# A change to a kernel

A Trainium2 kernel in raw Bass for eight cores. Each change is traced through the code before it is run; then its result is given, and at the end why.

## The inputs

From the reference program:

~~~python
D_MODEL = 1024
BATCH = 1
SEQ = 1024
DEPTH = 1
CHUNK = 64
PLE_DIM = 256
RET_HEADS = 4
RET_QK_DIM = 64
RET_V_DIM = 128
RET_ROT_BASE = 10000.0
ATT_Q_HEADS = 8
ATT_KV_HEADS = 2
ATT_HEAD_DIM = 64
WINDOW = 128
WINDOW_CHUNKS = WINDOW // CHUNK
ROPE_THETA = 500000.0
ROPE_DIM = ATT_HEAD_DIM // 4
D_FF = 2816
CONV_WIDTH = 3
LN_EPS = 1e-5
RMS_EPS = 1e-6
NEG_INF = -1e30
ALPHA = (2.0 * DEPTH) ** 0.25
BETA = (8.0 * DEPTH) ** -0.25
RET_Q_W = RET_HEADS * RET_QK_DIM
RET_V_W = RET_HEADS * RET_V_DIM
ATT_Q_W = ATT_Q_HEADS * ATT_HEAD_DIM
ATT_KV_W = ATT_KV_HEADS * ATT_HEAD_DIM
IN_WIDTHS = (RET_Q_W, RET_Q_W, RET_V_W, RET_V_W, ATT_Q_W, ATT_KV_W, ATT_KV_W)
IN_SCALES = (1.0, 1.0, BETA, 1.0, 1.0, 1.0, BETA)
IN_SPLITS = tuple(int(s) for s in np.cumsum(IN_WIDTHS)[:-1])
IN_COLS = sum(IN_WIDTHS)
MIX_WIDTH = RET_V_W + ATT_Q_W
kernel_name = "hybrid_retention_swa_sink_layer"
_drawn_inputs = setup_inputs
def setup_inputs(seed: int = 0) -> dict:
    key = jax.random.key(seed)
    ks = jax.random.split(key, 16)
    def nrm(k, shape, scale):
        return jax.random.normal(k, shape, jnp.float32) * scale
    x = nrm(ks[0], (BATCH, SEQ, D_MODEL), 1.0)
    p = nrm(ks[1], (DEPTH, BATCH, SEQ, PLE_DIM), 1.0)
    positions = (jax.random.randint(ks[2], (BATCH, 1), 0, 4096, jnp.int32)
                 + jnp.arange(SEQ, dtype=jnp.int32)[None, :])
    col_scale = jnp.concatenate([jnp.full((w,), s, jnp.float32) for w, s in zip(IN_WIDTHS, IN_SCALES)])
    w_in = nrm(ks[3], (DEPTH, D_MODEL, IN_COLS), D_MODEL ** -0.5) * col_scale
    w_out = nrm(ks[4], (DEPTH, MIX_WIDTH, D_MODEL), MIX_WIDTH ** -0.5 * BETA)
    attn_sinks = nrm(ks[5], (DEPTH, ATT_Q_HEADS), 0.5)
    ln1_g = 1.0 + nrm(ks[6], (DEPTH, D_MODEL), 0.02)
    ln1_b = nrm(ks[7], (DEPTH, D_MODEL), 0.02)
    w_up = nrm(ks[8], (DEPTH, D_MODEL, 2 * D_FF), D_MODEL ** -0.5)
    conv_w = nrm(ks[9], (DEPTH, CONV_WIDTH, 2 * D_FF), CONV_WIDTH ** -0.5)
    conv_b = nrm(ks[10], (DEPTH, 2 * D_FF), 0.02)
    w_down = nrm(ks[11], (DEPTH, D_FF, D_MODEL), D_FF ** -0.5 * BETA)
    ln2_g = 1.0 + nrm(ks[12], (DEPTH, D_MODEL), 0.02)
    ln2_b = nrm(ks[13], (DEPTH, D_MODEL), 0.02)
    w_ple_gate = nrm(ks[14], (DEPTH, D_MODEL, D_MODEL), D_MODEL ** -0.5)
    w_ple_proj = nrm(ks[15], (DEPTH, PLE_DIM, D_MODEL), PLE_DIM ** -0.5)
    return {"x": x, "p": p, "positions": positions, "w_in": w_in, "w_out": w_out,
            "attn_sinks": attn_sinks, "ln1_g": ln1_g, "ln1_b": ln1_b, "w_up": w_up,
            "conv_w": conv_w, "conv_b": conv_b, "w_down": w_down, "ln2_g": ln2_g,
            "ln2_b": ln2_b, "w_ple_gate": w_ple_gate, "w_ple_proj": w_ple_proj}
def setup_inputs(seed=0):
    import zlib
    import numpy as np
    out = dict(_drawn_inputs(seed))
    spreads = {}
    factors = {'attn_sinks': 8.0,
     'ln1_g': 2.9,
     'ln1_b': 3.079,
     'conv_b': 7.234,
     'ln2_g': 3.214,
     'ln2_b': 3.055}
    for name, (base, spread) in spreads.items():
        noise = np.random.default_rng([zlib.crc32(name.encode()), seed]).standard_normal(out[name].shape)
        drawn = base * np.exp(spread * noise) if base else spread * noise
        out[name] = __import__('jax').numpy.asarray(drawn.astype(out[name].dtype))
    for name, factor in factors.items():
        out[name] = (out[name] * factor).astype(out[name].dtype)
    return out
~~~

## The kernel

This version passes the check below. Parts that the changes do not touch are left out, as marked.

~~~python
import itertools
import numpy as np
import concourse.bass as bass
from concourse import mybir
from contextlib import ExitStack
P = 128
CORES = 8
TOKENS = 1024
MODEL = 1024
NK = MODEL // P
CHUNK = 64
RET_HEADS, RET_QK, RET_V = 4, 64, 128
PAIRS = RET_HEADS // 2
Q_HEADS, KV_HEADS, HEAD = 8, 2, 64
GROUP = Q_HEADS // KV_HEADS
FF = 2816
NF = FF // P
ROPE_DIM = HEAD // 4
HALF_R, HALF_A = RET_QK // 2, ROPE_DIM // 2
ALPHA = 2.0 ** 0.25
LN_EPS, RMS_EPS = 1e-5, 1e-6
HALO = 2
QW = P + HALO
WIN = 2 * P
Q0 = WIN - QW
PRE_T = TOKENS // P - 2
W = 512
MASKED = -1e30
WARM_UP = 8
ANGLE_MAGIC = 1.5 * 2.0 ** 23
TWO_PI = (6.28125, 1.9340515136718750e-3, 1.2551362e-6)
PI_BELOW = 3.1415925
EXCHANGE = [(d + HALF_A) % ROPE_DIM if d < ROPE_DIM else d for d in range(32)]
A_FREQ_R, A_FREQ_A, A_FREQ_PRE = 0, 1, 2
A_END = A_FREQ_PRE + HALF_R
B_QDEC = 0
B_KDEC = B_QDEC + PAIRS * QW
B_KDEC_PRE = B_KDEC + RET_HEADS
B_SDEC = B_KDEC_PRE + PRE_T * RET_HEADS
B_IDENT = B_SDEC + PAIRS
B_DECAY = B_IDENT + P
B_DECAY_H = B_DECAY + RET_HEADS * P
B_END = B_DECAY_H + RET_HEADS * HALO
C_PREV_MASK, C_HALO_KEEP = 0, 1
S_SINK, S_SINK_H, S_LN1 = 2, 6, 8
S_END = S_LN1 + 2 * NK
UNIT = 2048
SLOTS = 14
PREVIOUS = ["xT0", "xT1", "xT2", "x0", "x1", "x2"]
OTHERS = ["xw", "rk_hi", "x0_hi", "x1_hi", "x2_hi", "kx"]
GATES = 4
UNITS = ["rk", "xw", "rk_hi", "akv", "rq", "aq0", "aq1", "rg0", "rg1", "rv0", "rv1", "xT0", "xT1", "xT2", "x0", "x0_hi",
         "x1", "x1_hi", "x2", "x2_hi", "kx", "out3", "out0", "out1", "out2"]
LEAD = ["rk", "akv"]
LEAD_CUTS = (0, 1, 2, 4, 6, NK)
SLOT = {"akv": 0, "rq": 1, "aq0": 2, "aq1": 3, "rg0": 4, "rg1": 5, "xT0": 6, "xT1": 7, "rk": 8, "rv0": 9, "rv1": 10,
        "rk_hi": 11, "xw": 12, "xT2": 13, "x0": 0, "x1": 1, "x2": 2, "x0_hi": 3, "x1_hi": 4, "x2_hi": 5, "kx": 6, "out3": 7,
        "out0": 8, "out1": 11, "out2": 13}
TURNS = [0, 3, 1, 4, 2, 5, 6, 9, 10, 8]
GATE_HI = [12, 7, 13, 11]
# ... lines 61 to 63 left out
GATE_PARTS = 4
GATE_FROM = 4
# ... lines 66 to 69 left out
    SLOT[_u] = _ring.pop(0)
# ... lines 71 to 73 left out
SHARED = [u for u in UNITS if u not in PREVIOUS + OTHERS + LEAD] + ["ple"]
def build(nc, lead, xw, x_units, w_units, cst_a_in, cst_q_in, cst_b_in, small_in, pos_in, conv_in, ln2, pT_in, out):
    fp32, f32r = mybir.dt.float32, mybir.dt.float32r
    ALU, ACT, AX = mybir.AluOpType, mybir.ActivationFunctionType, mybir.AxisListType
    ctx = ExitStack()
    with ctx:
        offsets = {}
        place = {"next": nc.sbuf_base + (-nc.sbuf_base) % 64}
        def sb(name, shape, dt=fp32):
            t = nc.alloc_sbuf_tensor_at(name, [P] + list(shape), dt, offset=place["next"])
            offsets[t.name] = place["next"]
            size = 4 * int(np.prod(shape))
            place["next"] += size + (-size) % 32
            assert place["next"] <= nc.sbuf_top, name
            return t
        def over(name, first, shape, dt=fp32):
            return nc.alloc_sbuf_tensor_at(name, [P] + list(shape), dt, offset=offsets[first.name])
        def sem(name):
            return ctx.enter_context(nc.semaphore(name))
        slots = [sb(f"slot{j}", [UNIT]) for j in range(SLOTS)]
        parts = [over(f"part{j}", slots[j], [UNIT], f32r) for j in range(SLOTS)]
        rk_hi, rk_lo = parts[SLOT["rk_hi"]][:, :], parts[SLOT["rk"]][:, :]
        xT = slots[SLOT["xw"]][:, :].rearrange("p (k t) -> p k t", k=NK)
        cst_a, cst_b = sb("cst_a", [A_END]), sb("cst_b", [B_END])
        small = sb("small", [S_END])
# ... lines 99 to 101 left out
        minus_half, eps_rms, eps_ln = sb("minus_half", [1]), sb("eps_rms", [1]), sb("eps_ln", [1])
        res, res_sq = sb("res", [NK, QW]), sb("res_sq", [NK, QW])
        mixT, hT = sb("mixT", [NK, QW]), sb("hT", [NK, QW])
        rstd1, bias_h, halo = sb("rstd1", [QW]), sb("bias_h", [NK]), sb("halo", [NK, HALO])
        newton = sb("newton", [QW])
        pT = sb("pT", [2, P])
        ple_w = over("ple_w", res, [UNIT])
        assert offsets[res.name] + 4 * UNIT <= offsets[mixT.name]
        x_hi = [over("x_hi0", res, [UNIT], f32r), over("x_hi1", mixT, [UNIT], f32r)]
        first_half = place["next"]
        xT2_hi = sb("xT2_hi", [UNIT], f32r)
        tall_hi = {"xT0": x_hi[0][:, :], "xT1": x_hi[1][:, :], "xT2": xT2_hi[:, :]}
        flat_hi = {f"x{j}": parts[SLOT[f"x{j}_hi"]][:, :] for j in range(3)}
        N_TRIG = 2 * WIN + PRE_T * HALF_R
        posi, pos = sb("posi", [WIN + PRE_T], mybir.dt.int32), sb("pos", [WIN + PRE_T])
# ... lines 117 to 127 left out
        k_pre = sb("k_pre", [PRE_T, RET_HEADS * RET_QK])
        k_hi = over("k_hi", rk_raw, [PRE_T, RET_HEADS * RET_QK], f32r)
        assert offsets[rk_raw.name] + 4 * PRE_T * RET_HEADS * RET_QK <= offsets[rkT.name]
        k_lo = over("k_lo", k_pre, [PRE_T, RET_HEADS * RET_QK], f32r)
        w_sums, w_sum, x_sum = over("w_sums", rq_rot, [4, NK]), over("w_sum", sin, [NK]), over("x_sum", by_sin, [QW])
        kx = slots[SLOT["kx"]][:, :].rearrange("p (k c) -> p k c", k=NK)
        hg = over("hg", k_pre, [NK, QW + 1])
        state_o = sb("state_o", [PAIRS, RET_V])
        k_prev = sb("k_prev", [RET_HEADS * RET_QK])
        score, score_h = sb("score", [RET_HEADS, P]), sb("score_h", [RET_HEADS, HALO])
        probs, probs_h = sb("probs", [2, 4, P]), sb("probs_h", [KV_HEADS, P])
        u0, u_shift = over("u0", probs, [2, QW]), over("u_shift", probs_h, [2])
        probsT, probsT_h = sb("probsT", [2, 4, P]), sb("probsT_h", [KV_HEADS, GROUP * HALO])
        stat = sb("stat", [3, 6, 4])
        y_sq, y_normed, y_rstd = sb("y_sq", [2, 2 * QW]), sb("y_normed", [2, 2 * QW]), sb("y_rstd", [2, 2 * QW])
        k_tables = over("k_tables", y_sq, [2, PRE_T, RET_HEADS, HALF_R])
        assert offsets[y_sq.name] + 4 * 2 * PRE_T * RET_HEADS * HALF_R <= place["next"]
        cos_k, sin_k = k_tables[:, 0, :, :, :], k_tables[:, 1, :, :, :]
        swapped = over("swapped", probs, [2 * WIN + PAIRS * QW])
        rk_sw, rq_sw = swapped[:, 0:2 * WIN], swapped[:, 2 * WIN:2 * WIN + PAIRS * QW]
        place["end"], place["next"] = place["next"], first_half
        conv_ab, g_ff = sb("conv_ab", [2, 2, P]), sb("g_ff", [2, P])
        g_hi, g_lo = sb("g_hi", [4, P], f32r), sb("g_lo", [4, P], f32r)
        down_hi, down_lo = sb("down_hi", [3, MODEL], f32r), sb("down_lo", [3, MODEL], f32r)
        gains = sb("gains", [2, MODEL])
        bn, mean = sb("bn", [2, 6]), sb("mean", [2])
        var2, rstd2 = sb("var2", [1]), sb("rstd2", [1])
        centred, h2 = sb("centred", [MODEL]), sb("h2", [MODEL])
        h2T_hi, h2T_lo = sb("h2T_hi", [NK, P], f32r), sb("h2T_lo", [NK, P], f32r)
        sig, o = sb("sig", [MODEL]), sb("o", [MODEL])
        assert max(place["next"], place["end"]) <= nc.sbuf_top
        gate_hi = [parts[j][:, :] for j in GATE_HI]
        ident = cst_b[:, B_IDENT:B_DECAY]
        decayT = cst_b[:, B_DECAY:B_DECAY_H].rearrange("p (h i) -> p h i", h=RET_HEADS)
        decayT_h = cst_b[:, B_DECAY_H:B_END].rearrange("p (h i) -> p h i", h=RET_HEADS)
        q_decay = cst_b[:, B_QDEC:B_KDEC].rearrange("p (n i) -> p n i", n=PAIRS)
        k_decay = cst_b[:, B_KDEC:B_KDEC_PRE]
        k_decay_pre = cst_b[:, B_KDEC_PRE:B_SDEC].rearrange("p (t h) -> p t h", t=PRE_T)
        state_decay = cst_b[:, B_SDEC:B_IDENT]
        prev_mask, halo_keep = small[:, C_PREV_MASK:C_PREV_MASK + 1], small[:, C_HALO_KEEP:C_HALO_KEEP + 1]
        sink, sink_h = small[:, S_SINK:S_SINK_H], small[0:GROUP * HALO, S_SINK_H:S_LN1]
        ln1_g, ln1_b = small[:, S_LN1:S_LN1 + NK], small[:, S_LN1 + NK:S_END]
        trig_r = (cos[:, 0:WIN], sin[:, 0:WIN])
        trig_a = (cos[:, WIN:2 * WIN], sin[:, WIN:2 * WIN])
        trig_pre = tuple(t[:, 2 * WIN:N_TRIG].rearrange("p (t f) -> p t f", t=PRE_T) for t in (cos, sin))
        banks = [ctx.enter_context(nc.psum_tensor(f"bank{j}", [P, W], fp32)) for j in range(8)]
        def bank(j):
            return banks[j][:, :]
        U_BANK, D_BANK, T_BANK, GATE_BANK = ((6, 7), (0, 2)), (3, 1), (6, 7, 1, 2), (0, 3, 6)
        OUT_BANK, GROUPS = (0, 7, 6), (slice(0, 3), slice(3, 6), slice(6, NK))
        Z_TILES = (slice(0, 2), slice(2, 5), slice(5, NK))
        Z_LAST = Z_TILES[-1]
        PIECES = (slice(0, W), slice(W, 2 * W - P), slice(2 * W - P, 2 * W))
        def before(u):
            return next((v for v in reversed(UNITS[:UNITS.index(u)]) if SLOT[v] == SLOT[u]), None)
        landed = {u: sum(SLOT[v] == SLOT[u] and v not in OTHERS + LEAD for v in UNITS[:n + 1])
                  for n, u in enumerate(UNITS)}
        def unit(u, shape, buffer=slots):
            t = buffer[SLOT[u]][:, :]
            return t.rearrange("p (a b) -> p a b", a=shape[0]) if len(shape) == 2 else \
                t.rearrange("p (a b c) -> p a b c", a=shape[0], b=shape[1])
        unit_in = [sem(f"unit_in{j}") for j in range(SLOTS)]
        lead_in = {u: [sem(f"{u}_in{j}") for j in range(len(LEAD_CUTS) - 1)] for u in ("rk", "xw", "akv")}
        cst_a_s, cst_q_s, cst_b_s, pos_s, small_s, conv_s, pT_s, gains_s = (
            sem(n) for n in ("cst_a", "cst_q", "cst_b", "pos", "small", "conv", "pT", "gains"))
        out_s = sem("out")
        filled, alpha_s = sem("filled"), sem("alpha")
        angle_s, sine_s = sem("angle"), sem("sine")
        proj_rk, proj_ak, proj_rq, proj_aq, proj_v, proj_rg = (
            sem("proj_" + n) for n in ("rk", "ak", "rq", "aq", "v", "rg"))
        raw_rk, raw_ak, raw_rq, raw_aq = (sem("raw_" + n) for n in ("rk", "ak", "rq", "aq"))
        swap_rk, swap_rq = sem("swap_rk"), sem("swap_rq")
        rot_rk, rot_ak, rot_rq, rot_aq = (sem("rot_" + n) for n in ("rk", "ak", "rq", "aq"))
        v_s, v_even_s, silu_s = sem("v"), sem("v_even"), sem("silu")
        rk_hi_s, rk_lo_s, xT_lo_s, x_lo_s, x_hi_s = (
            sem(n) for n in ("rk_hi", "rk_lo", "xT_lo", "x_lo", "x_hi"))
        pre_proj, pre_read, pre_rot, k_hi_s, k_lo_s = (sem(n) for n in ("pre_proj", "pre_read", "pre_rot", "k_hi", "k_lo"))
        kprev_T, kprev_s = sem("kprev_T"), sem("kprev")
        r_score, r_decayed = sem("r_score"), sem("r_decayed")
        a_score, a_max, a_rest, a_exp, a_prob, a_pT, a_pT_s, a_y, a_mix = (
            sem("a_" + n) for n in ("score", "max", "rest", "exp", "prob", "pT", "pT_s", "y", "mix"))
        kx_done, kx_s, own_done, own_s, st_done, st_s = (
            sem(n) for n in ("kx_done", "kx", "own_done", "own", "st_done", "st"))
        r_y, r_sq, r_ms, r_rstd, r_mix = (sem("r_" + n) for n in ("y", "sq", "ms", "rstd", "mix"))
        o_done, r_added = sem("o_done"), sem("r_added")
        l_weights, l_mean, l_x, l_sq, l_var, l_rstd, l_z, l_h, l_halo = (
            sem("l_" + n) for n in ("weights", "mean", "x", "sq", "var", "rstd", "z", "h", "halo"))
        u_done, c_init, c_a, c_done, gelu_s, g_mul, g_hi_s, g_lo_s, down_hi_s, down_lo_s, d_done, d_half = (
            sem(n) for n in ("u_done", "c_init", "c_a", "c_done", "gelu", "g_mul", "g_hi", "g_lo", "down_hi", "down_lo",
                             "d_done", "d_half"))
        ple_s, l_hg, l_h_last, u0_s = (sem(n) for n in ("ple", "l_hg", "l_h_last", "u0"))
        ple_done, centred_d, centred_a = sem("ple_done"), sem("centred_d"), sem("centred_a")
        n_var, n_rstd, n_cg, n_h, n_T, n_hi, n_lo = (
            sem("n_" + n) for n in ("var", "rstd", "cg", "h", "T", "hi", "lo"))
        gate_hi_s, gate_lo_s = sem("gate_hi"), sem("gate_lo")
        gt_done, sig_s, gt_add = (sem(n) for n in ("gt_done", "sig", "gt_add"))
        dve_s, act_s = sem("dve"), sem("act")
        FILLS = 7
        GATE_TASKS = GATES * GATE_PARTS
        QUARTER = MODEL // 4
        def gate_part(q):
            return q // GATE_PARTS, slice(q % GATE_PARTS * (UNIT // GATE_PARTS),
                                          (q % GATE_PARTS + 1) * (UNIT // GATE_PARTS))
        def wait_unit(engine, u):
            engine.wait_ge(unit_in[SLOT[u]], 16 * landed[u])
        def lead_tile(u, j):
            a, b = LEAD_CUTS[j:j + 2]
            return slots[SLOT[u]][:, a * WIN:b * WIN]
        def lead_part(u, j):
            a, b = LEAD_CUTS[j:j + 2]
            flat, at = (xw, 0) if u == "xw" else (lead, LEAD.index(u) * P * UNIT)
            return flat[at + a * P * WIN:at + b * P * WIN].rearrange("(p c) -> p c", p=P)
        def flat_block(k, t):
            j, at = divmod((k * PRE_T + t) * P, UNIT)
            return j, slice(at, at + P)
        FLAT_READ = [max(k for k in range(NK) for t in range(PRE_T) if flat_block(k, t)[0] == j) + 1 for j in range(3)]
        def last_use(u):
            kind = u.rstrip("0123456789")
            j = int(u[len(kind):] or 0)
            return {"rk": (pre_proj, PRE_T), "rk_hi": (pre_proj, PRE_T), "xw": (l_x, 1),
                    "akv": (proj_v, 1), "rq": (proj_rq, 1), "aq": (proj_aq, j + 1), "rg": (proj_rg, j + 1),
                    "rv": (st_done, 1), "kx": (st_done, 1),
                    "xT": (pre_proj, 2 * j + 2),
                    "x": (kx_done, FLAT_READ[j % 3]), "x0_hi": (kx_done, FLAT_READ[0]), "x1_hi": (kx_done, FLAT_READ[1]),
                    "x2_hi": (kx_done, FLAT_READ[2]),
                    "out": (o_done, (1, 2, 2, 3)[j % 4]),
                    "up": (u_done, 2 * j + 2), "down": (down_lo_s, 2 * j + 2)}[kind]
        block = ctx.enter_context(nc.Block())
        @block.sync
        def _(sp):
            def load(u):
                if before(u):
                    sp.wait_ge(*last_use(before(u)))
                src = x_units[PREVIOUS.index(u)] if u in PREVIOUS else w_units[SHARED.index(u)]
                sp.dma_start(slots[SLOT[u]][:, :], src).then_inc(unit_in[SLOT[u]], 16)
            for j in range(len(LEAD_CUTS) - 1):
                sp.dma_start(lead_tile("rk", j), lead_part("rk", j)).then_inc(lead_in["rk"][j], 16)
                if j % 2:
                    sp.dma_start(lead_tile("akv", j), lead_part("akv", j)).then_inc(lead_in["akv"][j], 16)
                if j == 2:
                    sp.dma_start(posi[:, :], pos_in).then_inc(pos_s, 16)
                    sp.dma_start(cst_a[:, :], cst_a_in).then_inc(cst_a_s, 16)
            load("rq")
            sp.dma_start(cst_b[:, 0:B_IDENT], cst_q_in).then_inc(cst_q_s, 16)
            for u in ("aq0", "aq1", "rg0", "rg1"):
                load(u)
            sp.dma_start(small[:, :], small_in).then_inc(small_s, 16)
            sp.dma_start(cst_b[:, B_IDENT:B_END], cst_b_in).then_inc(cst_b_s, 16)
            for u in UNITS[UNITS.index("rv0"):UNITS.index("kx")]:
                if u not in OTHERS:
                    load(u)
            sp.dma_start(pT[:, :, :], pT_in).then_inc(pT_s, 16)
            sp.dma_start(conv[:, :, :], conv_in).then_inc(conv_s, 16)
            for u in UNITS[UNITS.index("out3"):]:
                if u == f"up{NF // 2}":
                    sp.wait_ge(o_done, 3)
                    sp.dma_start(gains[:, :, :], ln2).then_inc(gains_s, 16)
                load(u)
            sp.wait_ge(l_var, 1)
            sp.wait_ge(l_h, Z_LAST.start)
            sp.wait_ge(l_h_last, 1)
            sp.dma_start(ple_w[:, :], w_units[SHARED.index("ple")]).then_inc(ple_s, 16)
            for n, cols in enumerate(PIECES):
                sp.wait_ge(gt_add, n + 1)
                sp.dma_start(out[:, cols], o[:, cols]).then_inc(out_s, 16)
            sp.wait_ge(out_s, 16 * len(PIECES))
        @block.tensor
        def _(pe):
            mm = nc.tensor.matmul
            def three(dst, a_hi, a_lo, b_hi, b_lo, first, last):
                mm(dst, a_hi, b_hi, start=first, stop=False)
                mm(dst, a_hi, b_lo, start=False, stop=False)
                return mm(dst, a_lo, b_hi, start=False, stop=last)
            def columns(dst, w, x):
                for k in range(NK):
                    last = mm(dst, w(k), x(k), start=k == 0, stop=k == NK - 1)
                return last
            def tokens(dst, x, w):
                for k in range(NK):
                    last = mm(dst, x(k), w(k), start=k == 0, stop=k == NK - 1)
                return last
            def window(k):
                return xT[:, k, :]
            def queries(k):
                return xT[:, k, Q0:WIN]
# ... lines 313 to 316 left out
            RK_BANK = (0, 7)
            def lead_piece(u, k):
                if k in LEAD_CUTS:
                    pe.wait_ge(lead_in[u][LEAD_CUTS.index(k)], 16)
# ... lines 321 to 336 left out
            def project(u, dst, done):
                wait_unit(pe, u)
                w = unit(u, (NK, 256))
                for n in range(2):
                    last = columns(dst[:, n * QW:(n + 1) * QW], lambda k: w[:, k, n * P:(n + 1) * P], queries)
                last.then_inc(done, 1)
# ... lines 343 to 377 left out
            def transpose(dst, src, rows=P):
                return nc.tensor.transpose(dst, src, ident[0:rows, 0:rows])
# ... lines 380 to 390 left out
            PRE_BANK = (7, 0)
# ... lines 392 to 460 left out
            def retention_out(h):
                return bank(1 + h // 2)[:, (h % 2) * QW:(h % 2 + 1) * QW]
            def values_of(block, h):
                return rv[:, block, h * RET_V:(h + 1) * RET_V]
# ... lines 465 to 480 left out
            OUT_TILES = [range(g.start, g.stop) for g in GROUPS]
            def out_part(n, heads, first, last):
                for k in heads:
                    for m in OUT_TILES[n]:
                        w = unit(f"out{m // 2}", (NK, 256))
                        i = m - OUT_TILES[n][0]
                        ins = mm(bank(OUT_BANK[n])[:, i * QW:(i + 1) * QW], w[:, k, (m % 2) * P:(m % 2 + 1) * P],
                                 mixT[:, k, :], start=first and k == heads[0] and i == 0,
                                 stop=last and k == heads[-1] and m == OUT_TILES[n][-1], skip_group_check=True)
                return ins
# ... lines 491 to 545 left out
                def high(half):
                    cols = slice(half * W, (half + 1) * W)
                    mm(bank(D_BANK[half]), g_hi[:, f % 4, :], down_hi[:, f % 3, cols], start=False, stop=False,
                       skip_group_check=True)
                    mm(bank(D_BANK[half]), g_hi[:, f % 4, :], down_lo[:, f % 3, cols], start=False, stop=False,
                       skip_group_check=True)
                def low(half):
                    cols = slice(half * W, (half + 1) * W)
                    if half == 0:
                        pe.wait_ge(g_lo_s, f + 1)
                    return mm(bank(D_BANK[half]), g_lo[:, f % 4, :], down_hi[:, f % 3, cols], start=False,
                              stop=f == NF - 1, skip_group_check=True)
# ... lines 558 to 565 left out
            def residual():
                pe.wait_ge(alpha_s, 1)
                for k in range(NK):
                    mm(bank(D_BANK[k // 4])[:, (k % 4) * P:(k % 4 + 1) * P], hT[:, k, HALO:QW], alpha_ident[:, :],
                       start=k % 4 == 0, stop=False, skip_group_check=True)
# ... lines 571 to 578 left out
            def embed(parts):
                for q, k in parts:
                    dst = bank(4 + q // 2)[:, q % 2 * QUARTER:(q % 2 + 1) * QUARTER]
                    last = mm(dst, pT[:, k, :], ple_rows[:, k, q * QUARTER:(q + 1) * QUARTER], start=k == 0, stop=k == 1)
                return last
            EMBED = [(q, k) for q in range(4) for k in range(2)]
# ... lines 585 to 592 left out
            def turn(q):
                pe.wait_ge(n_h, q + 1)
                for i in range(2):
                    last = transpose(bank(T_BANK[q])[:, i * P:(i + 1) * P],
                                     h2[:, q * QUARTER + i * P:q * QUARTER + (i + 1) * P])
                last.then_inc(n_T, 1)
            def gate_columns(k, piece):
                return slice((k % 2) * MODEL + piece.start, (k % 2) * MODEL + piece.stop)
            def gate_high_rows(n, k):
                dst = bank(GATE_BANK[n])[:, 0:PIECES[n].stop - PIECES[n].start]
                cols = gate_columns(k, PIECES[n])
                if n == 0 and k % 2 == 0:
                    pe.wait_ge(n_hi, k // 2 + 1)
                mm(dst, h2T_hi[:, k, :], gate_hi[k // 2][:, cols], start=k == 0, stop=False)
                mm(dst, h2T_hi[:, k, :], parts[SLOT[f"gate{k // 2}"]][:, cols], start=False, stop=False)
            def gate_low_rows(n, k):
                dst = bank(GATE_BANK[n])[:, 0:PIECES[n].stop - PIECES[n].start]
                if n == 0 and k % 4 == 0:
                    pe.wait_ge(n_lo, k // 4 + 1)
                return mm(dst, h2T_lo[:, k, :], gate_hi[k // 2][:, gate_columns(k, PIECES[n])], start=False,
                          stop=k == NK - 1)
            turn(0)
            turn(1)
            embed(EMBED[7:]).then_inc(ple_done, 1)
            pe.wait_ge(gate_lo_s, GATE_TASKS)
            for k in range(4):
                gate_high_rows(0, k)
            turn(2)
            turn(3)
            for k in range(4):
                gate_low_rows(0, k)
            for k in range(4, NK):
                gate_high_rows(0, k)
            for k in range(4, NK):
                last = gate_low_rows(0, k)
            last.then_inc(gt_done, 1)
            for n in range(1, len(PIECES)):
                for k in range(NK):
                    gate_high_rows(n, k)
                for k in range(NK):
                    last = gate_low_rows(n, k)
                last.then_inc(gt_done, 1)
        @block.scalar
        def _(act):
            A = nc.scalar.activation
            steps = {"n": 0}
            def copy(dst, src):
                return A(dst, src, ACT.Copy)
            def split_hi(dst, u):
                act.wait_ge(unit_in[SLOT[u]], 16 * landed[u])
                return copy(dst, slots[SLOT[u]][:, :])
            for j in range(len(LEAD_CUTS) - 1):
                act.dma_start(lead_tile("xw", j), lead_part("xw", j)).then_inc(lead_in["xw"][j], 16)
                if j % 2 == 0:
                    act.dma_start(lead_tile("akv", j), lead_part("akv", j)).then_inc(lead_in["akv"][j], 16)
            act.wait_ge(filled, 1)
            copy(newton[:, 0:P], ones_rms[:, :])
            def swap(dst, src, done):
                for at in (0, RET_QK):
                    for a, b in ((at, at + HALF_R), (at + HALF_R, at)):
                        act.dma_start(dst[a:a + HALF_R, :], src[b:b + HALF_R, :]).then_inc(done, 16)
            for j in range(len(LEAD_CUTS) - 1):
                act.wait_ge(lead_in["rk"][j], 16)
            copy(rk_hi, slots[SLOT["rk"]][:, :]).then_inc(rk_hi_s, 1)
            for n in range(PAIRS):
                act.wait_ge(proj_rk, n + 1)
                copy(rk_raw[:, n, :], bank((0, 7)[n])[:, 0:WIN]).then_inc(raw_rk, 1)
            act.wait_ge(proj_ak, 1)
            copy(ak_raw[:, :], bank(1)[:, 0:WIN]).then_inc(raw_ak, 1)
            act.wait_ge(proj_v, 1)
            copy(av[:, :, :].rearrange("p b e -> p (b e)"), bank(2)[:, 0:256]).then_inc(v_s, 1)
            act.wait_ge(raw_rk, 2)
            swap(rk_sw, rk_raw[:, :, :].rearrange("p n t -> p (n t)"), swap_rk)
# ... lines 666 to 668 left out
            act.wait_ge(proj_rq, 1)
            copy(rq_raw[:, :, :].rearrange("p n t -> p (n t)"), bank(4)[:, 0:2 * QW]).then_inc(raw_rq, 1)
            for j in range(2):
                act.wait_ge(proj_aq, j + 1)
                copy(aq_raw[:, 2 * j:2 * j + 2, :].rearrange("p n t -> p (n t)"), bank(6 + j)[:, 0:2 * QW])\
                    .then_inc(raw_aq, 1)
                if j == 0:
# ... lines 676 to 678 left out
            def tall_split(j):
                split_hi(tall_hi[f"xT{j}"], f"xT{j}").then_inc(x_hi_s, 1)
            tall_split(0)
            def flat_split(j):
                act.wait_ge(*last_use(before(f"x{j}_hi")))
                split_hi(flat_hi[f"x{j}"], f"x{j}").then_inc(x_hi_s, 1)
            def exps(n, src, dst, rows, blocks):
                act.wait_ge(a_max, n + 1)
                act.wait_ge(a_rest, n // 2 + 1)
                for b in range(blocks):
                    A(dst[0:rows, b, :], src[0:rows, b * P:(b + 1) * P], ACT.Exp, bias=stat[0:rows, n, 1, b:b + 1],
                      scale=HEAD ** -0.5, accum_out=stat[0:rows, n, 2, b:b + 1])
                A(stat[0:rows, n, 4, 0:blocks], stat[0:rows, n, 3, 0:blocks], ACT.Exp).then_inc(a_exp, 1)
# ... lines 692 to 696 left out
            act.wait_ge(proj_v, 2)
            copy(rv[:, 0, :], bank(3)).then_inc(v_s, 1)
            for j in range(2):
                flat_split(j)
            act.wait_ge(proj_v, 3)
            copy(rv[:, 1, :], bank(4)).then_inc(v_s, 1)
            flat_split(2)
            for j in range(2):
# ... lines 705 to 707 left out
            for e in range(2):
                act.wait_ge(a_pT, e + 1)
                copy(probsT[:, e, :, :].rearrange("p b q -> p (b q)"), bank(1 + e)).then_inc(a_pT_s, 1)
            act.wait_ge(a_pT, 3)
            copy(probsT_h[:, :, :].rearrange("p g q -> p (g q)"), bank(3)[:, 0:16]).then_inc(a_pT_s, 1)
            for t in range(PRE_T):
                act.wait_ge(pre_rot, t + 1)
                copy(k_hi[:, t, :], k_pre[:, t, :]).then_inc(k_hi_s, 1)
            act.wait_ge(a_y, 1)
            for e in range(2):
                copy(mixT[:, 4:8, HALO + e * CHUNK:HALO + (e + 1) * CHUNK],
                     bank(4)[:, e * 256:(e + 1) * 256].rearrange("p (c i) -> p c i", c=GROUP))
            copy(mixT[:, 4:8, 0:HALO], bank(5)[:, 0:8].rearrange("p (c i) -> p c i", c=GROUP)).then_inc(a_mix, 1)
            def take_kx(k):
                act.wait_ge(kx_done, k + 1)
                copy(kx[:, k, :], bank((7, 0)[k % 2])[:, 0:256]).then_inc(kx_s, 1)
            for k in range(NK):
                take_kx(k)
# ... lines 726 to 742 left out
            def rsqrt(y, v, eps):
                A(y, v, ACT.Ln, bias=eps).then_inc(act_s, 1)
                steps["n"] += 1
                act.wait_ge(act_s, steps["n"])
                return A(y, y, ACT.Exp, scale=-0.5)
# ... lines 748 to 750 left out
            for n, tiles in enumerate(GROUPS):
                act.wait_ge(r_added, n + 1)
                A(res_sq[:, tiles, :].rearrange("p m t -> p (m t)"), res[:, tiles, :].rearrange("p m t -> p (m t)"),
                  ACT.Square).then_inc(l_sq, 1)
            act.wait_ge(l_var, 1)
# ... lines 756 to 761 left out
            def down_split(f):
                if f % 2 == 0:
                    wait_unit(act, f"down{f // 2}")
                if f >= 3:
                    act.wait_ge(d_done, f - 2)
                copy(down_hi[:, f % 3, :], unit(f"down{f // 2}", (2, MODEL))[:, f % 2, :]).then_inc(down_hi_s, 1)
            def conv_first(f, part):
                if f == 0:
                    act.wait_ge(u0_s, part + 1)
                act.wait_ge(u_done, 2 * f + part + 1)
                if f >= 2 and part == 0:
                    act.wait_ge(g_mul, f - 1)
                par = conv[:, f, part * 4:part * 4 + 4]
                u = bank(U_BANK[f % 2][part]) if f else u0[:, part, :]
                A(conv_ab[:, f % 2, part, :], u[:, HALO:QW], ACT.Identity,
                  scale=par[:, 2:3], bias=par[:, 3:4]).then_inc(c_init, 1)
            def gate_high(q):
                j, cols = gate_part(q)
                wait_unit(act, f"gate{j}")
                copy(gate_hi[j][:, cols], slots[SLOT[f"gate{j}"]][:, cols]).then_inc(gate_hi_s, 1)
            down_split(0)
            for f in range(NF):
                conv_first(f, 0)
                act.wait_ge(c_a, f + 1)
                A(conv_ab[:, f % 2, 0, :], conv_ab[:, f % 2, 0, :], ACT.Gelu_apprx_tanh).then_inc(gelu_s, 1)
                conv_first(f, 1)
                if f < NF - 1:
                    down_split(f + 1)
                if GATE_FROM <= f < GATE_FROM + GATE_TASKS:
                    gate_high(f - GATE_FROM)
            for q in range(4):
                act.wait_ge(n_T, q + 1)
                copy(h2T_hi[:, 2 * q:2 * q + 2, :].rearrange("p k t -> p (k t)"), bank(T_BANK[q])[:, 0:QUARTER])\
                    .then_inc(n_hi, 1)
            for n, piece in enumerate(PIECES):
                act.wait_ge(gt_done, n + 1)
                A(sig[:, piece], bank(GATE_BANK[n])[:, 0:piece.stop - piece.start], ACT.Sigmoid).then_inc(sig_s, 1)
        @block.vector
        def _(dve):
            V = nc.vector
            steps = {"n": 0}
            def own(ins):
                ins.then_inc(dve_s, 1)
                steps["n"] += 1
            def settle():
                dve.wait_ge(dve_s, steps["n"])
            def split_lo(dst, src, hi):
                return V.tensor_tensor(dst, src, hi.bitcast(fp32), ALU.subtract)
            def unit_lo(u, hi):
                return split_lo(parts[SLOT[u]][:, :], slots[SLOT[u]][:, :], hi)
            dve.wait_ge(pos_s, 16)
            dve.wait_ge(cst_a_s, 16)
            own(V.tensor_copy(pos[:, :], posi[:, :]))
            settle()
            own(V.tensor_scalar(sin[:, 0:WIN], pos_w, cst_a[:, A_FREQ_R:A_FREQ_R + 1], None, ALU.mult))
            own(V.tensor_scalar(sin[:, WIN:2 * WIN], pos_w, cst_a[:, A_FREQ_A:A_FREQ_A + 1], None, ALU.mult))
# ... lines 818 to 841 left out
            dve.wait_ge(proj_rk, 2)
            split_lo(rk_lo, slots[SLOT["rk"]][:, :], rk_hi).then_inc(rk_lo_s, 1)
            dve.wait_ge(sine_s, 2)
            own(V.tensor_tensor(cos[:, :], cos[:, :], cos[:, :], ALU.mult))
            settle()
            own(V.tensor_scalar(cos[:, :], cos[:, :], -2.0, 1.0, ALU.mult, ALU.add))
            settle()
            def rotate(raw, swapped, trig, toks, n, products_read=None):
                if products_read is not None:
                    dve.wait_ge(*products_read)
# ... lines 852 to 869 left out
            def tables(view, c):
                shape = [P, PRE_T, RET_HEADS, HALF_R]
                return V.tensor_tensor(view, c.unsqueeze(2).to_broadcast(shape),
                                       k_decay_pre.unsqueeze(3).to_broadcast(shape), ALU.mult)
# ... lines 874 to 897 left out
            def tall_lo(j):
                dve.wait_ge(x_hi_s, j + 1)
                unit_lo(f"xT{j}", tall_hi[f"xT{j}"]).then_inc(xT_lo_s, 1)
            def flat_lo(j):
                dve.wait_ge(x_hi_s, PRE_T // 2 + j + 1)
                unit_lo(f"x{j}", flat_hi[f"x{j}"]).then_inc(x_lo_s, 1)
            def row_max(n, scores, rows, blocks):
                own(V.reduce_max(stat[0:rows, n, 0, 0:blocks], scores[0:rows, :].rearrange("p (b k) -> p b k", k=P),
                                 AX.X))
            def both(j):
                return stat[:, 0:2, j, :], stat[0:GROUP * HALO, 2, j, 0:KV_HEADS]
            def att_max():
                sinks = sink.unsqueeze(1).to_broadcast([P, 2, 4]), sink_h
                for top, snk in zip(both(0), sinks):
                    own(V.scalar_tensor_tensor(out=top, in0=top, scalar=HEAD ** -0.5, in1=snk, op0=ALU.mult,
                                               op1=ALU.max))
                settle()
                for neg, top, count in zip(both(1), both(0), (2, 1)):
                    V.tensor_scalar(neg, top, -1.0, None, ALU.mult).then_inc(a_max, count)
                for rest, snk, top in zip(both(3), sinks, both(0)):
                    V.tensor_tensor(rest, snk, top, ALU.subtract).then_inc(a_rest, 1)
            def att_normalise(n, dst, rows, blocks):
                dve.wait_ge(a_exp, n + 1)
                total = stat[0:rows, n, 5, 0:blocks]
                own(V.tensor_tensor(total, stat[0:rows, n, 2, 0:blocks], stat[0:rows, n, 4, 0:blocks], ALU.add))
                settle()
                own(V.reciprocal(total, total))
                settle()
                V.tensor_tensor(dst, dst, total.unsqueeze(2).to_broadcast([rows, blocks, P]), ALU.mult)\
                    .then_inc(a_prob, 1)
# ... lines 928 to 947 left out
            def pre_lo(t):
                dve.wait_ge(k_hi_s, t + 1)
                split_lo(k_lo[:, t, :], k_pre[:, t, :], k_hi[:, t, :]).then_inc(k_lo_s, 1)
# ... lines 951 to 982 left out
            def row_sums(j):
                wait_unit(dve, f"out{j}")
                own(V.reduce_sum(w_sums[:, j, :], unit(f"out{j}", (NK, 256)), AX.X))
# ... lines 986 to 1006 left out
            def refine(y, v, eps, tmp):
                own(V.scalar_tensor_tensor(out=tmp, in0=y, scalar=-0.5, in1=y, op0=ALU.mult, op1=ALU.mult))
                settle()
                own(V.scalar_tensor_tensor(out=tmp, in0=v, scalar=eps, in1=tmp, op0=ALU.add, op1=ALU.mult))
                settle()
                own(V.scalar_tensor_tensor(out=y, in0=tmp, scalar=1.5, in1=y, op0=ALU.add, op1=ALU.mult))
                settle()
# ... lines 1014 to 1030 left out
            def with_gain(n):
                tiles = GROUPS[n]
                shape = [P, tiles.stop - tiles.start, QW]
                dve.wait_ge(r_added, n + 1)
                V.tensor_tensor(hg[:, tiles, 0:QW], res[:, tiles, :], ln1_g[:, tiles].unsqueeze(2).to_broadcast(shape),
                                ALU.mult).then_inc(l_hg, 1)
# ... lines 1037 to 1048 left out
            def by_tile(x):
                return x.unsqueeze(2).to_broadcast([P, NK, HALO])
# ... lines 1051 to 1053 left out
            for n, tiles in enumerate(Z_TILES):
# ... lines 1055 to 1061 left out
                if n == 1:
                    settle()
                    V.tensor_tensor(hT[:, :, 0:HALO], halo[:, :, :], by_tile(bias_h[:, :]), ALU.add)\
                        .then_inc(l_halo, 1)
            dve.wait_ge(l_z, len(Z_TILES))
            V.tensor_tensor(hT[:, Z_LAST, HALO:QW], res[:, Z_LAST, HALO:QW],
                            ln1_b[:, Z_LAST].unsqueeze(2).to_broadcast([P, NK - Z_LAST.start, P]), ALU.add)\
# ... lines 1069 to 1082 left out
            def down_rest(f):
                dve.wait_ge(down_hi_s, f + 1)
                split_lo(down_lo[:, f % 3, :], unit(f"down{f // 2}", (2, MODEL))[:, f % 2, :], down_hi[:, f % 3, :])\
                    .then_inc(down_lo_s, 1)
            def conv_taps(f, part):
                dve.wait_ge(c_init, 2 * f + part + 1)
                par = conv[:, f, part * 4:part * 4 + 4]
                c = conv_ab[:, f % 2, part, :]
                for back in (1, 2):
                    u = (bank(U_BANK[f % 2][part]) if f else u0[:, part, :])[:, HALO - back:QW - back]
                    last = V.scalar_tensor_tensor(out=c, in0=u, scalar=par[:, 2 - back:3 - back], in1=c, op0=ALU.mult,
                                                  op1=ALU.add)
                    if back == 1:
                        own(last)
                        settle()
                last.then_inc((c_a, c_done)[part], 1)
# ... lines 1099 to 1111 left out
            def gate_low(q):
                j, cols = gate_part(q)
                dve.wait_ge(gate_hi_s, q + 1)
                split_lo(parts[SLOT[f"gate{j}"]][:, cols], slots[SLOT[f"gate{j}"]][:, cols], gate_hi[j][:, cols])\
                    .then_inc(gate_lo_s, 1)
# ... lines 1117 to 1128 left out
            settle()
            V.tensor_scalar(var2[:, :], mean[:, 1:2], LN_EPS, None, ALU.add).then_inc(n_var, 1)
            dve.wait_ge(gains_s, 16)
            for half in range(2):
                for q in (2 * half, 2 * half + 1):
                    cols = slice(q * QUARTER, (q + 1) * QUARTER)
                    V.scalar_tensor_tensor(out=centred[:, cols],
                                           in0=bank(D_BANK[half])[:, q % 2 * QUARTER:(q % 2 + 1) * QUARTER],
                                           scalar=mean[:, 0:1], in1=gains[:, 0, cols], op0=ALU.subtract, op1=ALU.mult)\
                        .then_inc(n_cg, 1)
                if half == 0:
                    dve.wait_ge(n_rstd, 1)
                for q in (2 * half, 2 * half + 1):
                    cols = slice(q * QUARTER, (q + 1) * QUARTER)
                    dve.wait_ge(n_cg, q + 1)
                    V.scalar_tensor_tensor(out=h2[:, cols], in0=centred[:, cols], scalar=rstd2[:, :],
                                           in1=gains[:, 1, cols], op0=ALU.mult, op1=ALU.add).then_inc(n_h, 1)
            for q in range(4):
                dve.wait_ge(n_hi, q + 1)
                last = split_lo(h2T_lo[:, 2 * q:2 * q + 2, :].rearrange("p k t -> p (k t)"),
                                bank(T_BANK[q])[:, 0:QUARTER],
                                h2T_hi[:, 2 * q:2 * q + 2, :].rearrange("p k t -> p (k t)"))
                if q % 2:
                    last.then_inc(n_lo, 1)
            dve.wait_ge(ple_done, 1)
            for n, piece in enumerate(PIECES):
# ... lines 1155 to 1160 left out
        def _(pool):
            G = nc.gpsimd
            fills = [(ones_rms[:, :], 1.0 / RET_V), (akT[:, :, :], 0.0), (rqT[:, :, :, :], 0.0),
                     (ones_ln[:, :], 1.0 / MODEL), (minus_half[:, :], -0.5),
                     (eps_rms[:, :], RMS_EPS), (eps_ln[:, :], LN_EPS)]
            for dst, value in fills:
                G.memset(dst, value).then_inc(filled, 1)
            pool.wait_ge(filled, FILLS)
            pool.wait_ge(cst_b_s, 16)
            G.tensor_scalar(alpha_ident[:, :], ident, ALPHA, None, ALU.mult).then_inc(alpha_s, 1)
            pool.wait_ge(alpha_s, 1)
            def split_lo(dst, src, hi):
                return G.tensor_tensor(dst, src, hi.bitcast(fp32), ALU.subtract)
            def unit_lo(u, hi):
                return split_lo(parts[SLOT[u]][:, :], slots[SLOT[u]][:, :], hi)
            pool.wait_ge(v_s, 1)
            G.tensor_copy(v_even[0:CHUNK, :], av[0:CHUNK, 1, :]).then_inc(v_even_s, 1)
            G.tensor_copy(v_even[CHUNK:P, :], av[CHUNK:P, 0, :]).then_inc(v_even_s, 1)
            pool.wait_ge(v_even_s, 2)
            pool.wait_ge(n_var, 1)
            G.tensor_tensor(rstd2[:, :], var2[:, :], minus_half[:, :], ALU.pow).then_inc(n_rstd, 1)
def constants():
    a = np.zeros((P, A_END), np.float64)
# ... lines 1184 to 1209 left out
def kernel(x, p, positions, w_in, w_out, attn_sinks, ln1_g, ln1_b, w_up, conv_w, conv_b,
# ... lines 1211 to 1218 left out
    def by_partition(w):
        return w.reshape(-1, P, w.shape[1]).transpose(1, 0, 2).reshape(P, -1)
# ... lines 1221 to 1233 left out
    def cut(w):
        return np.concatenate([w[:, i * WIN:j * WIN].reshape(-1) for i, j in itertools.pairwise(LEAD_CUTS)])
# ... lines 1236 to 1249 left out
    ln2 = a(np.tile(np.stack([np.asarray(t)[0] for t in (ln2_g, ln2_b)]), (P, 1, 1)))
# ... lines 1251 to 1254 left out
    for c in range(CORES):
        t0 = c * P
        before, window = x_all[t0:t0 + PRE_T * P], x_all[t0 + PRE_T * P:t0 + front + P]
        x_units = [by_partition(before[j * 256:(j + 1) * 256].T) for j in range(PRE_T // 2)] + \
                  list(before.reshape(PRE_T, P, NK, P).transpose(1, 2, 0, 3).reshape(P, 3, UNIT).transpose(1, 0, 2))
        core = np.zeros((P, 2), np.float32)
        core[:, C_PREV_MASK], core[:, C_HALO_KEEP] = (MASKED, 0.0) if c == 0 else (0.0, 1.0)
        in_maps.append({
# ... lines 1263 to 1265 left out
            "pos_in": a(np.concatenate([np.tile(pos_all[t0 + PRE_T * P:t0 + front + P], (P, 1)),
# ... lines 1267 to 1271 left out
    args = {n: nc.dram_tensor(n, t.shape, mybir.dt.from_np(t.dtype), kind="ExternalInput").ap()
            for n, t in in_maps[0].items()}
    args["out"] = nc.dram_tensor("out", (P, MODEL), mybir.dt.float32, kind="ExternalOutput").ap()
# ... lines 1275 to 1278 left out
~~~

## The check

Each version is built for the chip and then run in the instruction-level simulator with its race detector on. The run must end, and the outputs must be finite and agree with the reference within bounds. A version can fail by a data race, a semaphore race, a deadlock, NaN or inf, wrong values, a read of memory that it has not written, or a refusal by the build. The simulator fills memory that was never written with NaN and refuses most reads of bytes that still belong to an earlier tile.

## Change 1, to the kernel above

~~~diff
--- before.py
+++ after.py
@@ -153,6 +153,7 @@
         bn, mean = sb("bn", [2, 6]), sb("mean", [2])
         var2, rstd2 = sb("var2", [1]), sb("rstd2", [1])
         centred, h2 = sb("centred", [MODEL]), sb("h2", [MODEL])
+        h2T = over("h2T", res_sq, [NK, P])
         h2T_hi, h2T_lo = sb("h2T_hi", [NK, P], f32r), sb("h2T_lo", [NK, P], f32r)
         sig, o = sb("sig", [MODEL]), sb("o", [MODEL])
         assert max(place["next"], place["end"]) <= nc.sbuf_top
@@ -217,8 +218,8 @@
                              "d_done", "d_half"))
         ple_s, l_hg, l_h_last, u0_s = (sem(n) for n in ("ple", "l_hg", "l_h_last", "u0"))
         ple_done, centred_d, centred_a = sem("ple_done"), sem("centred_d"), sem("centred_a")
-        n_var, n_rstd, n_cg, n_h, n_T, n_hi, n_lo = (
-            sem("n_" + n) for n in ("var", "rstd", "cg", "h", "T", "hi", "lo"))
+        n_var, n_rstd, n_cg, n_h, n_T, n_hi, n_lo, n_raw = (
+            sem("n_" + n) for n in ("var", "rstd", "cg", "h", "T", "hi", "lo", "raw"))
         gate_hi_s, gate_lo_s = sem("gate_hi"), sem("gate_lo")
         gt_done, sig_s, gt_add = (sem(n) for n in ("gt_done", "sig", "gt_add"))
         dve_s, act_s = sem("dve"), sem("act")
@@ -226,8 +227,8 @@
         GATE_TASKS = GATES * GATE_PARTS
         QUARTER = MODEL // 4
         def gate_part(q):
-            return q // GATE_PARTS, slice(q % GATE_PARTS * (UNIT // GATE_PARTS),
-                                          (q % GATE_PARTS + 1) * (UNIT // GATE_PARTS))
+            first = q % GATE_PARTS * (UNIT // GATE_PARTS)
+            return q // GATE_PARTS, slice(first, first + (PIECES[0], PIECES[1])[q % 2].stop - q % 2 * W)
         def wait_unit(engine, u):
             engine.wait_ge(unit_in[SLOT[u]], 16 * landed[u])
         def lead_tile(u, j):
@@ -626,12 +627,16 @@
             for k in range(4, NK):
                 last = gate_low_rows(0, k)
             last.then_inc(gt_done, 1)
-            for n in range(1, len(PIECES)):
-                for k in range(NK):
-                    gate_high_rows(n, k)
-                for k in range(NK):
-                    last = gate_low_rows(n, k)
-                last.then_inc(gt_done, 1)
+            for k in range(NK):
+                gate_high_rows(1, k)
+            for k in range(NK):
+                last = gate_low_rows(1, k)
+            last.then_inc(gt_done, 1)
+            pe.wait_ge(n_raw, 4)
+            for k in range(NK):
+                last = mm(bank(GATE_BANK[2])[:, 0:P], h2T[:, k, :],
+                          slots[SLOT[f"gate{k // 2}"]][:, gate_columns(k, PIECES[2])], start=k == 0, stop=k == NK - 1)
+            last.then_inc(gt_done, 1)
         @block.scalar
         def _(act):
             A = nc.scalar.activation
@@ -793,6 +798,9 @@
                 act.wait_ge(n_T, q + 1)
                 copy(h2T_hi[:, 2 * q:2 * q + 2, :].rearrange("p k t -> p (k t)"), bank(T_BANK[q])[:, 0:QUARTER])\
                     .then_inc(n_hi, 1)
+            for q in range(4):
+                copy(h2T[:, 2 * q:2 * q + 2, :].rearrange("p k t -> p (k t)"), bank(T_BANK[q])[:, 0:QUARTER])\
+                    .then_inc(n_raw, 1)
             for n, piece in enumerate(PIECES):
                 act.wait_ge(gt_done, n + 1)
                 A(sig[:, piece], bank(GATE_BANK[n])[:, 0:piece.stop - piece.start], ACT.Sigmoid).then_inc(sig_s, 1)
~~~

### Trace

1. The diff, hunk by hunk.
 - `h2T = over("h2T", res_sq, [NK, P])`: a new fp32 view, 1024 floats per partition, at the offset of `res_sq`.
 - `n_raw`: one new semaphore.
 - `gate_part`: same start, new widths for the gate hi/lo split.
 - Tensor: the loop over pieces 1 and 2 is unrolled. Piece 1 keeps its form. Piece 2 waits `n_raw` 4, then does plain fp32 products of `h2T` and the raw gate slots into bank `GATE_BANK[2]`.
 - Scalar: four more copies from `bank(T_BANK[q])` into `h2T`, each incrementing `n_raw`.

2. `gate_part` by hand, with `UNIT // GATE_PARTS` = 512. `PIECES` is 0:512, 512:896, 896:1024.
 - q=0: first 0, width 512-0, columns 0:512.
 - q=1: first 512, width 896-512 = 384, columns 512:896.
 - q=2: columns 1024:1536. q=3: columns 1536:1920. q=15: gate 3, columns 1536:1920.
 - Columns 896:1024 and 1920:2048 of each slot are therefore never split.
 Does any remaining hi/lo product read an unsplit column? `gate_columns(k, PIECES[0])` and `PIECES[1]` give 0:512 and 512:896 for even k, and 1024:1536 and 1536:1920 for odd k. These are exactly the split ranges of both `gate_hi[j]` and the in-place low part. No unwritten `gate_hi` column is read.

3. Are the raw columns still raw when piece 2 reads them? `gate_low` writes `parts[SLOT[...]][:, cols]` over the same slot with the same `cols`, so 896:1024 and 1920:2048 keep the DMA data. `gate_columns(7, PIECES[2])` is 1920:2048 and `gate_columns(0, PIECES[2])` is 896:1024, a match. Has the DMA landed for the tensor queue? `gate_high` does `wait_unit` on every part, `gate_low` waits `gate_hi_s` q+1, and the tensor queue waits `gate_lo_s` at `GATE_TASKS` = 16 before its first gate product. The chain covers all four gate slots.

4. `h2T` memory. `res` and `res_sq` are 8*130 floats each, 4160 bytes, a multiple of 32, so `res_sq` starts 4160 bytes after `res`. `h2T` needs 4096 bytes and fits inside `res_sq`. But `ple_w` is `over("ple_w", res, [UNIT])`, 8192 bytes, so it reaches 4032 bytes into `res_sq`: `h2T` overwrites the PLE weights. Can a write come while `embed` still reads them? The last piece is `embed(EMBED[7:]).then_inc(ple_done, 1)`, ahead of `turn(2)` and `turn(3)` on the tensor queue. The scalar queue's first loop ends with `act.wait_ge(n_T, 4)`, and the `h2T` copies stand after it. The Trainium skill's TensorE page has matmuls start and complete in program order, so `n_T` at 4, incremented by a transpose of `turn(3)`, comes after the last embed product has completed. The overlap is ordered. The load of `ple_w` feeds those embed products and so precedes them; its wait in front of the first embed product is among left-out lines. The older `res_sq` contents belong to the first normalisation, far upstream of `turn`.

5. Who writes `h2T` before its first read? q=0 writes tiles 0:2, q=1 2:4, q=2 4:6, q=3 6:8, 128 columns each, `QUARTER` = 256 floats. All 1024 floats are written. `pe.wait_ge(n_raw, 4)` needs all four increments, which come from one engine only, so neither an early pass nor a mixed count is possible.

6. Deadlock: the scalar copies need only `n_T` 4. `turn(3)` follows `gate_high_rows(0, k)` for k up to 3, which needs `n_hi` 1 and 2; these come from the first scalar loop before its wait for `n_T` 3. The raw copies have no wait of their own. Piece 2 waits for them, and the sigmoids come later in the scalar queue. `gt_done` still reaches 3, one increment per piece. No cycle appears.

7. Bank 6 is both `T_BANK[0]` and `GATE_BANK[2]`. Can piece 2 overwrite transposes still being read? The scalar raw copy of bank 6 is done at `n_raw` 1. The vector read is covered by `gate_low_rows(0, 4)`, which waits `n_lo` 2, raised after the q=3 split. Both readers are finished. The first product, k=0, has `start=True`, and the group is alone in its bank, so the accumulation state is reset.

8. Operands of piece 2: `h2T[:, k, :]` is 128 by 128 fp32 as stationary, and the slot view is 128 by 128 fp32 as moving, with output columns 0:128. Both come from fp32 tensors and not from f32r views. The result is sum over k of h2 times the raw gate columns, the full-precision form of the three-term product. Values should agree at least as well. `sig[:, piece]` reads `bank(6)` 0:128, the same place.

9. The raw copies read the banks that the vector queue also reads: `split_lo(..., bank(T_BANK[q])[:, 0:QUARTER], ...)` waits only `n_hi` q+1. The scalar raw copy of q=0 is issued after the fourth `n_hi` copy. Does any wait order the vector's read of bank 6 with the raw copy of bank 6? None: the scalar queue does not wait on `n_lo`, and the vector queue does not wait on `n_raw`. The PSUM page of the Trainium skill counts simultaneous reads by ScalarE and VectorE of one bank and quadrant as a collision on silicon. So this is an unordered pair of reads in banks 6, 7, 1 and 2. No byte is changed by either reader, so it is not a read-write hazard.

10. Do the two reads overlap in time? The vector queue can begin q=0 after its last `n_h`. The tensor queue still has `turn(2)`, `turn(3)` and the products before them in front of the third and fourth `n_hi`. When `n_hi` reaches 4, the vector starts its q=3 read of bank 2 while the scalar goes to bank 6, then 7, then 1, then 2. The vector read of 256 columns is expected to finish before the scalar has done three copies of the same size. An actual overlap needs a vector queue lagging by several operations. The likely schedule has none, though no semaphore forbids it.

11. Weighing. Split ranges, the raw columns, the reuse of the PLE bytes, bank 6 reuse, counts and operands all close. The one open place is the unordered read against read of the transpose banks, which becomes a failure (B) only if the check counts two reads as a conflict without overlap, or if the schedule lets them meet. The riskiest new write, `h2T` over `ple_w`, is closed by `act.wait_ge(n_T, q + 1)` at q=3. The forecast is a pass, with B as the main alternative.

Verdict before the run: it passes the check (chance of passing: 64 in 100).

### Result

The version failed with a data race.

~~~text
PsumBankConflict: PSUM bank conflict (core 0): Activation READ(bank6) and the earlier DVE READ(bank6) both use PSUM bank 6, partitions 0-31, and nothing orders them: the earlier instruction is DVE instruction #360 and engine Activation is only synchronized with DVE instructions through #359.
Prior Instruction I-2920 : DVE TensorTensor out=[dt.float32r@h2T_lo_153_set:[[1024, 128], [1, 256]]] in=[dt.float32@bank6_set:[[512, 128], [1, 256]], dt.float32@h2T_hi_152_set:[[1024, 128], [1, 256]]] op=AluOpType.subtract 
Current Instruction I-2142 : ACT Activation out=[dt.float32@h2T_151_set:[[1024, 128], [1, 256]]] in=[dt.float32@bank6_set:[[512, 128], [1, 256]], 0, 1, 0] func=ActivationFunctionType.Copy  update:S[n_raw]++1
~~~

## Trying a fix

Step 9 found this: the Current Instruction I-2142 is the `h2T` copy for q=0, the Prior Instruction I-2920 (DVE #360) the `h2T_lo` split, both reading bank 6, and Activation is synchronized only through #359. Each raw copy needs a wait on `n_lo`.

~~~diff
--- before.py
+++ after.py
@@ -800,4 +800,5 @@
                     .then_inc(n_hi, 1)
             for q in range(4):
+                act.wait_ge(n_lo, q // 2 + 1)
                 copy(h2T[:, 2 * q:2 * q + 2, :].rearrange("p k t -> p (k t)"), bank(T_BANK[q])[:, 0:QUARTER])\
                     .then_inc(n_raw, 1)
~~~

`n_lo` 1 follows the vector reads of banks 6 and 7, and 2 follows those of banks 1 and 2, so all four raw copies become ordered. `n_lo` needs only `n_hi` up to 4, all raised in the earlier scalar loop, so no cycle arises. No count or space changes. The left-out lines and a fault hidden behind this one, in the `ple_w` overlap or the values of piece 2, are the remaining risk; a pass is expected. Chance of passing: 90 in 100.

The patched version passed the check.

The pass confirms that ordering the raw copies after the vector reads clears the report; the patched version was not run on a chip. The patch cures the fault and keeps the change. "Each raw copy needs a wait" is too strong: the waits are 1, 1, 2, 2, so those at q=0 and q=2 suffice. As `n_lo` rises at odd q, the q=0 copy can no longer overlap the vector's q=1 read.

## Why change 1 failed

Two engines on one PSUM bank and quadrant must be ordered, reads against reads included: the message and the Trainium skill's PSUM page both give this rule. Before the change the scalar queue read each transposed quarter once, and `dve.wait_ge(n_hi, q + 1)` put the vector read after it.

On a chip (not run) the pair is harmful if the reads overlap: the page reports `PSUM_COLLISION` and wrong data for readers. Nothing in the code prevents overlap, though the detector objects to missing order without needing it.

The trace in hindsight. Step 9 found the pair and the missing wait, then played it down: "No byte is changed by either reader, so it is not a read-write hazard." The PSUM page it had just cited says colliding readers mostly get wrong data, so two reads are a hazard there.

Step 10 went wrong in substituting likely timing for order: "An actual overlap needs a vector queue lagging by several operations." The message's ground is that "nothing orders them", so a duration estimate closes nothing. Its picture was also unproved: `n_T` at 4 shows only that the vector queue's `n_h` work is done, and in change 1 no semaphore kept the raw copies from running ahead of the vector reads that follow that work.

Step 11 made B depend on whether the check "counts two reads as a conflict without overlap" or the schedule lets them meet; the report answers the first with yes. Steps 4 and 7, on the reuse of the `ple_w` bytes and of bank 6, hold.

To carry over. When a change adds a second reader of a PSUM bank on another engine, look for waits, direct or through other engines, that order it against every access to that bank and quadrant by another engine; neither "both only read" nor an estimate of timing replaces it.
